# A change to a kernel

A Trainium2 kernel in raw Bass. Each change is traced through the code before it is run; then its result is given, and at the end why.

## The inputs

From the reference program:

~~~python
D_MODEL = 2048
BATCH = 1
SEQ = 256
DEPTH = 1
HG_HEADS = 8
HG_KDIM = 128
HG_VDIM = 128
HG_QF = HG_HEADS * HG_KDIM
HG_WIDTH = HG_HEADS * HG_VDIM
HG_CHUNK = 64
AT_HEADS = 16
AT_KV_HEADS = 2
AT_HEAD_DIM = 64
AT_GROUP = AT_HEADS // AT_KV_HEADS
AT_WIDTH = AT_HEADS * AT_HEAD_DIM
AT_KV_WIDTH = AT_KV_HEADS * AT_HEAD_DIM
WINDOW = 128
BLOCK = 128
D_FF = 4 * D_MODEL
EPS = 1e-6
SPLIT_SIZES = (HG_QF, HG_QF, HG_WIDTH, HG_WIDTH, AT_WIDTH, AT_KV_WIDTH, AT_KV_WIDTH, D_MODEL, D_MODEL)
D_IN = sum(SPLIT_SIZES)
N_DIFF_HEADS = 8
DIFF_QK_DIM = 64
DIFF_V_DIM = 2 * DIFF_QK_DIM
N_DSA_HEADS = 8
DSA_HEAD_DIM = 128
N_IDX_HEADS = 16
IDX_DIM = 64
INDEX_TOPK = 256
D_FF_2 = ((8 * D_MODEL // 3 + 255) // 256) * 256
ROPE_THETA = 500000.0
ROPE_FRACTION = 4
Q_BLOCK = 128
ADA_CHUNKS = 6
RMS_EPS = 1e-6
DIFF_Q = N_DIFF_HEADS * 2 * DIFF_QK_DIM
DIFF_K = N_DIFF_HEADS * 2 * DIFF_QK_DIM
DIFF_V = N_DIFF_HEADS * DIFF_V_DIM
DSA_Q = N_DSA_HEADS * DSA_HEAD_DIM
IDX_K = IDX_DIM
def setup_inputs(seed=0):
    out = dict(first_inputs(seed))
    for name, value in second_inputs(seed + 1).items():
        if name != "x":
            out[name + "_2"] = value
    return out
def setup_inputs(seed=0):
    import zlib
    import numpy as np
    out = dict(_drawn_inputs(seed))
    spreads = {}
    factors = {'q_norm': 3.48,
     'k_norm': 3.366,
     'sinks': 6.792,
     'g_attn_pre_2': 3.259,
     'g_attn_post_2': 4.676,
     'g_ffn_pre_2': 3.479,
     'g_ffn_post_2': 4.841,
     'lambda_q1_2': 64.0,
     'lambda_k1_2': 200.0,
     'lambda_q2_2': 4.103,
     'g_diff_sub_2': 5.543}
    for name, (base, spread) in spreads.items():
        noise = np.random.default_rng([zlib.crc32(name.encode()), seed]).standard_normal(out[name].shape)
        drawn = base * np.exp(spread * noise) if base else spread * noise
        out[name] = __import__('jax').numpy.asarray(drawn.astype(out[name].dtype))
    for name, factor in factors.items():
        out[name] = (out[name] * factor).astype(out[name].dtype)
    return out
~~~

## The kernel

This version passes the check below. Parts that the changes do not touch are left out, as marked.

~~~python
from contextlib import ExitStack
import numpy as np
import concourse.bass as bass
from concourse import mybir
F32 = mybir.dt.float32
F32R = mybir.dt.float32r
I32 = mybir.dt.int32
ACT = mybir.ActivationFunctionType
ALU = mybir.AluOpType
AX = mybir.AxisListType
P = 128
T = 256
D = 2048
ND = D // P
EPS = 1e-6
NEG = -1e30
TAKEN = -3e38
TOPK = 64
SC = 3 * P
QT = (slice(0, P), slice(P, SC))
# ... lines 21 to 23 left out
C_NMIX, C_NFFN, C_GAPRE, C_GAPOST, C_GFPRE, C_GFPOST, C_C, C_LB, C_HG, C_GD, C_QN, C_KN = (
# ... lines 25 to 30 left out
        self.panel = before.panel + sum(before.steps) if before else 0
        self.step = before.step + len(before.steps) if before else 0
        self.steps = steps
L1 = Layer(None, [4] * 11)
LGY = Layer(L1, [4, 2] * 8)
L4 = Layer(LGY, [4] * 4)
LF1 = Layer(L4, [4] * 32)
L7 = Layer(LF1, [4] * 11)
L8 = Layer(L7, [4] * 4)
LF2 = Layer(L8, ([4] * 12) * 2 + [4] * 6 + [3] * 4)
# ... lines 41 to 46 stand in the diff
N_SMALL = 10
def build(nc, x, norm_mix, w_in, lb_logits, hg_norm, q_norm, k_norm, sinks, w_hg_out, w_at_out,
          w_out, norm_ffn, w_up, w_down, c_2, positions_2, w_ada_2, b_ada_2, g_attn_pre_2,
# ... lines 50 to 52 left out
    xt_spill = nc.dram_tensor("xt_spill", (P, ND * T), F32, kind="Internal").ap()
    ctx = ExitStack()
    with ctx:
# ... lines 56 to 64 left out
        ada_acc = at("ada_acc", [P, 1024], F32, 120)
# ... lines 66 to 94 left out
        ada_ring1 = [ada_w[:, 0, :], ada_w[:, 1, :], ada_more1[:, 0, :], ada_more1[:, 1, :]]
        ada_ring2 = [ada_w[:, 0, :], ada_w[:, 1, :], ada_more2[:, 0, :], ada_more2[:, 1, :]]
        bada = cols[:, NCOL:NCOL + 96]
        csil = sm_cols[:, 0:16]
# ... lines 99 to 112 left out
        gf = sm_cols[:, 112:128]
# ... lines 114 to 145 left out
        ps = ctx.enter_context(nc.psum_tensor("ps", [P, 8, 512], F32))
        sems = {}
        def sem(name):
            if name not in sems:
                sems[name] = ctx.enter_context(nc.semaphore(name))
            return sems[name]
        raw_loaded = [sem(f"raw_loaded{i}") for i in range(RAW_SLOTS)]
# ... lines 153 to 159 stand in the diff
            v = w[0].rearrange("(k p) n -> p k n", p=P)
            return v[:, k0:k0 + (kt or v.shape[1]), :]
        win, win2 = kview(w_in), kview(w_in_2)
        G_HG, G_AT = 5376, 5376 + D
        @block.sync
        def _(sp):
            slots = raw[:].rearrange("p s (k n) -> p s k n", k=KT_PANEL)
            def load(p, slot, parts):
                sp.wait_ge(wl_ready, 2 * p + 2)
                for n, (c0, width, src) in enumerate(parts):
                    inc = 16 if n < len(parts) - 1 else PANEL_INC - 16 * n
# ... lines 171 to 176 stand in the diff
            with sp.Fori(0, 5) as i:
                for s in range(2):
                    for k in range(4):
                        load(8 * i + 4 * s + k, k, [(0, 512, win[:, 4 * k:4 * k + 4, bass.ds(1024 * i + 512 * s, 512)])])
# ... lines 181 to 187 stand in the diff
                        load(LGY.panel + 24 * i + 6 * s + k, (6 * s + k) % 4,
                             [(0, 256, ks(win, k)[:, :, bass.ds(n0 + G_HG, 256)]),
                              (256, 256, ks(win, k)[:, :, bass.ds(n0 + G_AT, 256)])])
                    for k in range(2):
# ... lines 192 to 197 stand in the diff
                with sp.Fori(0, steps // 2) as i:
                    for s in range(2):
                        for k in range(4):
# ... lines 201 to 206 stand in the diff
                for s in range(4):
# ... lines 208 to 218 stand in the diff
            wg, wu = kview(w_gate_2), kview(w_up_2)
            wd2 = w_down_2[0].rearrange("(k p) n -> p k n", p=P)
            with sp.Fori(0, 2) as c:
                for s in range(8):
                    for k in range(4):
# ... lines 224 to 233 stand in the diff
                    load(tail + 4 * s + k, k, [(0, 256, ks(wg, k)[:, :, 4096 + 256 * s:4352 + 256 * s]),
                                               (256, 256, ks(wu, k)[:, :, 4096 + 256 * s:4352 + 256 * s])])
            for s in range(4):
                for k in range(3):
                    load(tail + 24 + 3 * s + k, (3 * s + k) % 4,
                         [(0, 512, wd2[:, 32 + 4 * k:36 + 4 * k, 512 * s:512 * s + 512])])
            out_v = out[0].rearrange("(t p) d -> p t d", p=P)
            for q in range(4):
                sp.wait_ge(sem("out_rows"), 2 * q + 2)
                sp.dma_start(out_v[:, :, 512 * q:512 * q + 512], xout[:, :, 512 * q:512 * q + 512]
                             ).then_inc(sem("out_stored"), 16)
            sp.wait_ge(sem("out_stored"), 64)
# ... lines 246 to 254 left out
        NORM_FFN, NORM_A, NORM_MIXED, NORM_F, NORM_FF = range(5)
# ... lines 256 to 259 left out
        FILL_MIX, FILL_MIXED, FILL_FFN, FILL_A, FILL_ATT, FILL_F = range(6)
# ... lines 261 to 272 left out
        def vsems(name):
            return {s: sem(f"{name}_{s}") for s in (
                "scored", "masked", "peaked", "maxed", "expd", "weighted", "turned", "pt_ready", "mixed",
                "out_hi", "out_lo")}
        SWA = dict(groups=4, sm=smw1, pt=pt1, outs=4, tiles=2, free="out_lo", steps=9, s=vsems("swa"),
# ... lines 278 to 282 left out
        DIFF = dict(groups=4, sm=smw2, pt=pt2, outs=2, tiles=2, free="out_hi", steps=8, s=vsems("diff"),
# ... lines 284 to 288 left out
        DSA = dict(groups=2, sm=smw2, pt=pt2, outs=4, tiles=4, free="out_hi", steps=8, s=vsems("dsa"),
                   q=lambda g, m, qt: z[:, Z_SQ + 4 * g + m, qt * P:(qt + 1) * P],
                   k=lambda g, m: z[:, Z_SK, :],
                   v=lambda g, o, kt: vts[:, kt, :],
                   src=lambda o: o,
# ... lines 294 to 335 stand in the diff
                last = len(tiles) - 1
                for h in range(2 * panels):
                    slot = (2 * p + h) % WH_SLOTS
                    if split is not None:
                        pe.wait_ge(split[0], split[1] + 2 * h + 2)
                    pe.wait_ge(wl_ready, 2 * (p + dp) + h + 9)
                    for n, (c0, m) in enumerate(tiles):
                        b = bank(t, n)
                        for kk in range(2):
                            k = 2 * h + kk
                            end = k == 4 * panels - 1
                            x2 = rhs(n, k)
                            w0 = 512 * kk + c0
                            nc.tensor.matmul(ps[0:m, b, :], wh[:, slot, w0:w0 + m], x2, start=k == 0, stop=False)
                            mm = nc.tensor.matmul(ps[0:m, b, 0:T], wl[:, slot, w0:w0 + m], x2[:, 0:T],
                                                  start=False, stop=end)
# ... lines 352 to 358 stand in the diff
            def ada_sums(chunk, t, dt):
                pe.wait_ge(tile_summed, 4 * (t + dt) + 4)
                pe.wait_ge(ada_used, 16 * chunk + 20)
                for j in range(8):
                    mm = nc.tensor.matmul(ps[:, bank(t, 0), j:j + 1], ada_acc[:, j * P:(j + 1) * P], ones[:, 0:1],
                                          start=True, stop=True)
                mm.then_inc(ada_summed, 1)
            FULL = [(0, P), (P, P), (2 * P, P), (3 * P, P)]
            def from_hs(n, k):
# ... lines 368 to 370 left out
            def norm_sums(k, t):
                if k in AT_ONCE:
                    for j in range(4):
# ... lines 374 to 377 left out
                        mm.then_inc(sem("squares_read"), 1)
                else:
                    pe.wait_ge(tile_summed, 4 * t + 4)
# ... lines 381 to 388 left out
            def pair_sums(ns, b):
                for n in ns:
                    _, kind, row, _ = pair_norms[n]
# ... lines 392 to 474 left out
            pe.wait_ge(sem("hs_lo"), 8)
            for s in range(2):
                if s:
                    pe.wait_ge(sem("hs_lo"), ND)
                step(4 * s, 0, s, 0, FULL, from_hs, split=(sem("hs_lo"), 0) if s == 0 else None)
# ... lines 480 to 533 left out
            pe.wait_ge(tile_summed, 4 * LGY.step + 8)
# ... lines 535 to 555 left out
            attention(SWA)
            pe.wait_ge(SWA["s"]["out_lo"], 8)
            def from_heads(n, k):
                return (ohg if n < 2 else oat)[:, k, :]
# ... lines 560 to 572 stand in the diff
            def ffn_chunk(c, first=False):
                for s in range(4):
# ... lines 575 to 596 stand in the diff
                                 start=True, stop=True).then_inc(sem("rope_turned"), 1)
            def rope_turns(s):
                pe.wait_ge(tile_summed, 4 * (L7.step + s + 1) + 4)
                for j, r in enumerate(ropes_of(s)):
                    rope_turn(r, bank(L7.step + s + 1, 1 + j))
            for s in ROPE_STEPS:
# ... lines 603 to 611 stand in the diff
            for r in range(15, 18):
                pe.wait_ge(sem("rope_sin"), 15 if r < 17 else 16)
# ... lines 614 to 647 left out
            with pe.Fori(0, 2) as i:
                for s in range(2):
                    step(L8.panel + 4 * s, 8 * i, L8.step + s, 2 * i, FULL, from_hs,
                         split=(sem("hs_lo"), ND * FILL_ATT) if s == 0 else None)
            norm_sums(NORM_MIXED, LF2.step)
            pe.wait_ge(sem("rooted"), NORM_MIXED + 1)
            norm_sums(NORM_F, LF2.step)
            ff2_lo = sem("ff2_lo")
            with pe.Fori(0, 2) as c:
                for s in range(8):
                    step(LF2.panel + 4 * s, 48 * c, LF2.step + s, 12 * c, FULL, from_hs,
# ... lines 659 to 665 stand in the diff
                step(LF2.panel + 120 + 3 * s, 0, LF2.step + 30 + s, 0, FULL, from_ff, panels=3,
                     split=(ff2_lo, 32) if s == 0 else None)
# ... lines 668 to 676 left out
        def _(act):
            def feed(h, dp):
                if h >= N_HALVES:
                    return
                slot, q = (h // 2) % RAW_SLOTS, h % 2
                if q == 0:
                    act.wait_ge(raw_loaded[slot], PANEL_INC * (h // 8 + 1) + PANEL_INC // 4 * dp)
                act.wait_ge(half_used, h + 2 * dp + 1)
                nc.scalar.activation(wh[:, h % WH_SLOTS, :], raw[:, slot, HALF * q:HALF * (q + 1)], ACT.Copy
                                     ).then_inc(wh_ready, 1)
            def copy_halves(t, dt, p_end, dp, widths=(P, P, P, P)):
                last = len(widths) - 1
                for n, m in enumerate(widths):
                    if n < last:
                        act.wait_ge(tile_done, 3 * (t + dt) + n + 1)
                    else:
                        act.wait_ge(half_used, 2 * (p_end + dp) + 4)
                    act.wait_ge(tile_summed, 4 * (t + dt) + n + 5)
                    nc.scalar.activation(te[0:m, n, :], ps[0:m, bank(t, n), T:2 * T], ACT.Copy
                                         ).then_inc(half_copied, 1 if n < 3 and n < last else 4 - n)
            def square(k, j, ready, n):
                src, first, _, _ = norms[k]
                act.wait_ge(ready, n)
                if j >= 2:
                    if k in AT_ONCE:
                        act.wait_ge(sem("squares_read"), 4 * AT_ONCE.index(k) + j - 1)
# ... lines 703 to 707 left out
            def norm_root(k, t):
                if k in AT_ONCE:
                    act.wait_ge(sem("squares_read"), 4 * AT_ONCE.index(k) + 4)
                else:
                    act.wait_ge(sem("norm_summed"), AHEAD.index(k) + 1)
                nc.scalar.activation(rstd[:, 0, :], ps[:, bank(t, 0), 0:T], ACT.Sqrt, bias=eps, scale=1.0 / D
                                     ).then_inc(sem("rooted"), 1)
            def gain(k, j):
                if k not in RESIDUAL:
                    return
                src, first, col, _ = norms[k]
# ... lines 719 to 783 left out
                    for t in range(v["tiles"]):
# ... lines 785 to 836 left out
            def setup_funcs():
                act.wait_ge(sem("setup_values"), 1)
                nc.scalar.activation(csil, cols[:, C_C:C_C + ND], ACT.Silu).then_inc(sem("setup_funcs"), 1)
                nc.scalar.activation(lbc, lbc, ACT.Exp).then_inc(sem("setup_funcs"), 1)
                nc.scalar.activation(lame, lamd, ACT.Exp).then_inc(sem("setup_funcs"), 1)
# ... lines 842 to 856 left out
            def two_steps(lay, i):
                for s in range(2):
                    p, t = lay.panel + 4 * s, lay.step + s
                    for h in range(8):
                        feed(2 * p + h + 4, 8 * i)
                    copy_halves(t, 2 * i, p + 4, 8 * i)
# ... lines 863 to 923 left out
            def gates_and_outputs(s, i):
                p, t = LGY.panel + 6 * s, LGY.step + 2 * s
                for h in range(8):
                    feed(2 * p + h + 4, 12 * i)
                copy_halves(t, 4 * i, p + 4, 12 * i)
                for n in range(4):
                    act.wait_ge(tile_summed, 4 * (t + 4 * i) + n + 9)
                    nc.scalar.activation(gt[:, n, :], ts[:, n, :], ACT.Sigmoid).then_inc(sem("gate_ready"), 1)
                for h in range(4):
                    feed(2 * p + 12 + h, 12 * i)
                    if s == 7:
                        mixed_high(MIXED_EARLY[h])
                copy_halves(t + 1, 4 * i, p + 6, 12 * i)
# ... lines 937 to 971 left out
            last_steps(LF1.panel + 96 + 16, LF1.step + 28, NORM_A, sem("xt_updated"), 64)
            norm_root(NORM_A, L7.step)
            hs_high(FILL_A, shift=norms[NORM_A][3])
            with act.Fori(0, 3) as i:
                two_steps(L7, i)
            for s in ROPE_STEPS:
                for h in range(8):
                    feed(2 * (L7.panel + 4 * s) + h + 4, 0)
# ... lines 980 to 986 stand in the diff
                nc.scalar.activation(vtd[:, :, 2 * b:2 * b + 2, :],
                                     ps[:, 2 + b, :].rearrange("p (k h c) -> p k h c", k=2, h=2), ACT.Copy
# ... lines 989 to 1015 left out
            def gated(p, dp, t, dt, u):
                for h in range(8):
                    feed(2 * p + h + 4, dp)
                copy_halves(t, dt, p + 4, dp)
                for n in range(2):
                    act.wait_ge(tile_summed, 4 * (t + dt) + n + 9)
                    nc.scalar.activation(gt[:, n, :], ts[:, n, :], ACT.Silu).then_inc(sem("silu_ready"), 1)
                for n in range(2):
                    act.wait_ge(sem("ff2_value"), u[0] + u[1] + n + 1)
                    nc.scalar.activation(ff[:, u[2] + n, 0:T], ts[:, 2 + n, :], ACT.Copy).then_inc(sem("ff2_hi"), 1)
# ... lines 1026 to 1043 left out
        def _(dve):
# ... lines 1045 to 1050 left out
            def feed(h, dp):
                if h >= N_HALVES:
                    return
                slot, q = (h // 2) % RAW_SLOTS, h % 2
                dve.wait_ge(wh_ready, h + 2 * dp + 1)
                nc.vector.tensor_tensor(wl[:, h % WH_SLOTS, :], raw[:, slot, HALF * q:HALF * (q + 1)],
                                        wh[:, h % WH_SLOTS, :], ALU.subtract).then_inc(wl_ready, 1)
# ... lines 1058 to 1074 left out
                                                   op0=ALU.mult, op1=ALU.subtract).then_inc(sem("hs_lo"), 1)
# ... lines 1076 to 1087 left out
                dve.wait_ge(sem("rooted"), k + 1)
# ... lines 1089 to 1092 left out
                                        ).then_inc(sem("hs_lo"), 1)
            def norm_fill(k, fill):
                src, first, gain, _ = norms[k]
# ... lines 1096 to 1099 left out
                            dve.wait_ge(sem("hs_lo"), ND * fill + j - 3)
# ... lines 1101 to 1105 left out
            def norm_residual(k):
                src, first, _, _ = norms[k]
# ... lines 1108 to 1123 left out
            def pair_scale(ns, banks):
                for i, n in enumerate(ns):
                    t0, _, _, gain = pair_norms[n]
# ... lines 1127 to 1131 left out
            def attention(v, low=None, between=None, first=None):
                s, sm, outs = v["s"], v["sm"], v["outs"]
                def mask_and_max(g):
# ... lines 1135 to 1137 left out
                    for m in range(4):
                        dve.wait_ge(s["scored"], 4 * g + m + 1)
                        dst = sm[:, b, m, :]
                        if v is SWA:
                            slope = float(np.float32(2.0) ** np.float32(-8.0 * (4 * g + m + 1) / 16))
                            ins = nc.vector.scalar_tensor_tensor(out=dst, in0=mask[:], scalar=-slope, in1=ps[:, m, 0:SC],
                                                                 op0=ALU.mult, op1=ALU.add)
                        else:
                            scale, add = (0.125, mask) if v is DIFF else (float(P) ** -0.5, selm)
                            ins = nc.vector.scalar_tensor_tensor(out=dst, in0=ps[:, m, 0:SC], scalar=scale, in1=add[:],
# ... lines 1148 to 1150 left out
                    for qt in range(2):
                        ins = nc.vector.tensor_reduce(mx[:, b, :].rearrange("p (m a) -> p m a", a=2)[:, :, qt],
# ... lines 1153 to 1192 left out
                    for t in range(v["tiles"]):
                        i = v["tiles"] * g + t
# ... lines 1195 to 1233 left out
                                               op0=ALU.mult, op1=ALU.subtract).then_inc(sem("hs_lo"), 1)
# ... lines 1235 to 1244 left out
                dve.wait_ge(sem("setup_funcs"), 3)
# ... lines 1246 to 1273 left out
            def to_z(i, s, t):
                for n in range(4):
                    total(t, 2 * i, n, z[:, 8 * i + 4 * s + n, :])
# ... lines 1277 to 1286 left out
            def two_steps(lay, i, finish):
                for s in range(2):
                    p, t = lay.panel + 4 * s, lay.step + s
                    for h in range(8):
                        feed(2 * p + h + 4, 8 * i)
                    finish(i, s, t)
# ... lines 1293 to 1348 left out
            for i in range(10):
# ... lines 1350 to 1359 left out
                if 1 <= i <= 8:
                    h = i - 1
                    dve.wait_ge(sem("hg_kv"), 2 * h + 2)
                    for c in range(3):
                        kv = ps[:, 4 + h % 2, c * P:(c + 1) * P]
                        if c == 0:
                            ins = nc.vector.tensor_copy(st[:, h % 2, 0, :], kv)
                        else:
                            dve.wait_ge(sem("hg_state"), 3 * h + c)
                            ins = nc.vector.scalar_tensor_tensor(
                                out=st[:, h % 2, c, :], in0=st[:, h % 2, c - 1, :],
                                scalar=dl[:, h % 4, c:c + 1], in1=kv, op0=ALU.mult, op1=ALU.add)
                        ins.then_inc(sem("hg_state"), 1)
# ... lines 1373 to 1380 left out
            for j in range(4):
                o = z[:, Z_HI + 2 * j:Z_HI + 2 * j + 2, :]
                dve.wait_ge(sem("pair_normed"), j + 6)
                nc.vector.tensor_tensor(o, o, z[:, Z_HG + 2 * j:Z_HG + 2 * j + 2, :], ALU.mult
                                        ).then_inc(sem("hg_gated"), 1)
            for h in range(8):
                dve.wait_ge(sem("ohg_hi"), h + 1)
# ... lines 1388 to 1393 stand in the diff
                                        bada[:, bass.ds(8 * chunk, 8)], ALU.add).then_inc(ada_read, 1)
            def gates_and_outputs(s, i):
# ... lines 1396 to 1403 stand in the diff
                    if s == 7 and h >= 8:
                        mixed_low(MIXED_EARLY[h - 8])
                dve.wait_ge(sem("gate_ready"), 8 * i + 4 * s + 4)
                for n in range(4):
                    total(t + 1, 4 * i, n, ts[:, n, :])
                for n in range(4):
                    summed(t + 1, 4 * i, n)
                    nc.vector.tensor_tensor(ts[:, n, :], ts[:, n, :], gt[:, n, :], ALU.mult
                                            ).then_inc(sem("gated"), 1)
                for n in range(2):
                    dve.wait_ge(sem("gated"), 8 * i + 4 * s + n + 3)
                    nc.vector.tensor_tensor(z[:, 4 * i + 2 * s + n + Z_MIX, :], ts[:, n, :], ts[:, 2 + n, :],
                                            ALU.add).then_inc(sem("mixture"), 1)
            def mixed_low(tiles):
                for j in tiles:
                    dve.wait_ge(sem("hs_hi"), ND * FILL_MIXED + j + 1)
                    nc.vector.tensor_tensor(hs[:, j, T:2 * T], z[:, Z_MIX + j, :], hs[:, j, 0:T], ALU.subtract
                                            ).then_inc(sem("hs_lo"), 1)
# ... lines 1422 to 1428 left out
            def to_x(i, s, t):
                for n in range(4):
                    total(t, 2 * i, n, ts[:, n, :])
                for n in range(4):
                    summed(t, 2 * i, n)
                    x1 = xt[:, 8 * i + 4 * s + n, :]
                    nc.vector.tensor_tensor(x1, x1, ts[:, n, :], ALU.add).then_inc(sem("xt_updated"), 1)
            last_steps(L4.panel, NORM_FFN, lambda s: to_x(0, s, L4.step + s))
            def ffn_steps(c, steps, first=False):
                for s in steps:
# ... lines 1439 to 1446 stand in the diff
                            fold(NORM_A, s - 5)
                    for n in range(4):
                        total(t, 8 * c, n, ts[:, n, :])
                    if s < 4:
                        u = 4 * s
                        for n in range(4):
                            summed(t, 8 * c, n)
                            nc.vector.tensor_tensor(ts[:, n, :], ts[:, n, :], rstd[:, 0, :], ALU.mult
# ... lines 1455 to 1464 left out
                    else:
                        for n in range(4):
                            summed(t, 8 * c, n)
                            x1 = xt[:, 4 * (s - 4) + n, :]
                            nc.vector.tensor_tensor(x1, x1, ts[:, n, :], ALU.add).then_inc(sem("xt_updated"), 1)
            ffn_steps(0, range(8), first=True)
            with dve.Fori(1, 3) as c:
                ffn_steps(c, range(8))
            ffn_steps(3, range(8))
            def modulate(dst, m0, c0, one):
                link(nc.vector.scalar_tensor_tensor(out=dst, in0=mod[:, m0:m0 + ND], scalar=one,
                                                    in1=cols[:, c0:c0 + ND], op0=ALU.add, op1=ALU.mult))
# ... lines 1477 to 1484 stand in the diff
                if r >= 2:
                    dve.wait_ge(sem("rope_done"), r - 1)
                nc.vector.tensor_tensor(ts[:, 2 * (r % 2):2 * (r % 2) + n, :],
                                        ps[:, b, 0:n * T].rearrange("p (a t) -> p a t", a=n),
                                        trig[:, w, 1, :].unsqueeze(1).to_broadcast([P, n, T]), ALU.mult
# ... lines 1490 to 1493 left out
            def rope_add(r):
                t0, n, _ = ropes[r]
                dve.wait_ge(sem("rope_cos"), r + 1)
                nc.vector.tensor_tensor(z[:, t0:t0 + n, :], z[:, t0:t0 + n, :], ts[:, 2 * (r % 2):2 * (r % 2) + n, :],
                                        ALU.add).then_inc(sem("rope_done"), 1)
            for s in ROPE_STEPS:
# ... lines 1500 to 1507 stand in the diff
                        rope_add(ropes_of(s)[h - 5])
                for n in range(4 if s < 10 else 3):
# ... lines 1510 to 1513 left out
                if r > 15:
                    rope_add(r - 1)
# ... lines 1516 to 1523 stand in the diff
            for i in range(16):
                dve.wait_ge(sem("idx_relu"), i + 1)
                for qt in range(2):
                    if i:
                        dve.wait_ge(sem("idx_added"), 2 * i + qt - 1)
                    nc.vector.scalar_tensor_tensor(out=sc[:, QT[qt]], in0=rl[:, i % 4, QT[qt]],
                                                   scalar=iw[:, qt, i:i + 1], in1=sc[:, QT[qt]],
                                                   op0=ALU.mult, op1=ALU.add).then_inc(sem("idx_added"), 1)
            dve.wait_ge(sem("idx_added"), 32)
            picked = sem("picked")
            def pick(g):
                n = 8 * g
                for _ in range(TOPK // 8 // 4):
                    for find in (True, False):
                        for qt in range(2):
                            if n >= 2:
                                dve.wait_ge(picked, n - 1)
                            if find:
                                ins = nc.vector.max(m8[:, qt, :], sc[:, QT[qt]])
                            else:
                                ins = nc.vector.match_replace(sc[:, QT[qt]], m8[:, qt, :], sc[:, QT[qt]], TAKEN)
                            ins.then_inc(picked, 1)
# ... lines 1546 to 1557 left out
            for j in range(ND):
                dve.wait_ge(sem("hs_hi"), ND * FILL_ATT + j + 1)
                nc.vector.tensor_tensor(hs[:, j, T:2 * T], z[:, Z_DV + j, :], hs[:, j, 0:T], ALU.subtract
                                        ).then_inc(sem("hs_lo"), 1)
            last_steps(L8.panel, NORM_MIXED, lambda s: to_z(0, s, L8.step + s))
# ... lines 1563 to 1571 stand in the diff
                    dve.wait_ge(sem("silu_ready"), u[0] + u[1] + n + 1)
                    summed(t, dt, 2 + n)
                    nc.vector.tensor_tensor(ts[:, 2 + n, :], ts[:, 2 + n, :], gt[:, n, :], ALU.mult
                                            ).then_inc(sem("ff2_value"), 1)
                for n in range(2):
                    dve.wait_ge(sem("ff2_hi"), u[0] + u[1] + n + 1)
                    nc.vector.tensor_tensor(ff[:, u[2] + n, T:2 * T], ts[:, 2 + n, :], ff[:, u[2] + n, 0:T],
                                            ALU.subtract).then_inc(sem("ff2_lo"), 1)
            def accumulate(t, dt, s):
                for n in range(4):
                    total(t, dt, n, ts[:, n, :])
                for n in range(4):
                    summed(t, dt, n)
                    y = z[:, Z_FF2 + 4 * s + n, :]
                    nc.vector.tensor_tensor(y, y, ts[:, n, :], ALU.add).then_inc(sem("ff_added"), 1)
            with dve.Fori(0, 2) as c:
# ... lines 1588 to 1598 stand in the diff
            dve.wait_ge(sem("ff_added"), 48)
            norm_residual(NORM_FF)
# ... lines 1601 to 1649 left out
~~~

## The check

Each version is built for the chip and then run in the instruction-level simulator with its race detector on. The run must end, and the outputs must be finite and agree with the reference within bounds. A version can fail by a data race, a semaphore race, a deadlock, NaN or inf, wrong values, a read of memory that it has not written, or a refusal by the build. The simulator fills memory that was never written with NaN and refuses most reads of bytes that still belong to an earlier tile. The race detector takes semaphore waits and drains, with what follows from them, as order. Queue order serves between TensorE's matmuls and transposes, except in the row-tile case below; on another engine it does not order a compute instruction's write after an earlier compute instruction's read, whatever the distance. It also counts as data races, when nothing orders them, two engines on one PSUM bank and 32-partition quadrant, reads included; two matmuls from different row tiles of one tiling mode into one bank and quadrant; and two Pool instructions in which different Q7 cores both read or both write the same 16 partitions, the cores being counted from each operand's start partition. A wait on an engine's compute instruction covers its earlier compute instructions. Most reads of SBUF or PSUM bytes last written under another tensor's name are refused, padding included.

## Change 1, to the kernel above

~~~diff
--- before.py
+++ after.py
@@ -41,6 +41,7 @@
 N_PANELS = LF2.panel + sum(LF2.steps)
 N_HALVES = 2 * N_PANELS
 WH_SLOTS = 4
+ADA_HALVES = [{0: 0, 2: 1, 5: 2, 7: 3}, {0: 4, 2: 5, 5: 6, 7: 7}, {0: 8, 2: 9, 5: 10, 7: 11}, {0: 12, 1: 13, 2: 14, 3: 15}]
 RAW_SLOTS = 4
 PANEL_INC = 64
 N_VECTORS = 15
@@ -153,7 +154,7 @@
         wh_ready, wl_ready, half_used = sem("wh_ready"), sem("wl_ready"), sem("half_used")
         tile_done, half_copied, tile_summed = sem("tile_done"), sem("half_copied"), sem("tile_summed")
         ada_loaded = [sem(f"ada_loaded{i}") for i in range(4)]
-        ada_scaled, ada_used, ada_summed, ada_read = sem("ada_scaled"), sem("ada_used"), sem("ada_summed"), sem("ada_read")
+        ada_used, ada_summed, ada_read = sem("ada_used"), sem("ada_summed"), sem("ada_read")
         vectors_loaded, small_loaded, x_loaded = sem("vectors_loaded"), sem("small_loaded"), [sem("x_loaded0"), sem("x_loaded1")]
         block = ctx.enter_context(nc.Block())
         def kview(w, k0=0, kt=None):
@@ -171,6 +172,10 @@
                     sp.dma_start(slots[:, slot, :, c0:c0 + width], src).then_inc(raw_loaded[slot], inc)
             def ks(v, k):
                 return v[:, KT_PANEL * k:KT_PANEL * (k + 1)]
+            def ada_load(chunk, k, ring):
+                sp.wait_ge(ada_used, 16 * chunk + k + 1)
+                sp.dma_start(ring[k % 4], w_ada_2[0, k * P:(k + 1) * P, bass.ds(1024 * chunk, 1024)]
+                             ).then_inc(ada_loaded[k % 4], 16)
             for t in range(2):
                 sp.dma_start(xin[:, t, :], x[0, t * P:(t + 1) * P, :]).then_inc(x_loaded[t], 16)
             sp.wait_ge(vectors_loaded, 16 * N_VECTORS)
@@ -181,7 +186,7 @@
             for k in range(4):
                 load(40 + k, k, [(0, 256, ks(win, k)[:, :, 5120:5376])])
             whg, wat = (kview(w).rearrange("p k (c n) -> p k c n", n=256) for w in (w_hg_out, w_at_out))
-            with sp.Fori(0, 2) as i:
+            for i in range(2):
                 for s in range(4):
                     n0 = 1024 * i + 256 * s
                     for k in range(4):
@@ -192,6 +197,11 @@
                         load(LGY.panel + 24 * i + 6 * s + 4 + k, (6 * s + 4 + k) % 4,
                              [(0, 256, ks(whg, k)[:, :, bass.ds(4 * i + s, 1), :].rearrange("p k c n -> p k (c n)")),
                               (256, 256, ks(wat, k)[:, :, bass.ds(4 * i + s, 1), :].rearrange("p k c n -> p k (c n)"))])
+                    if (i, s) == (0, 3):
+                        sp.wait_ge(sem("swa_out_lo"), 8)
+                    if 3 <= 4 * i + s < 7:
+                        for k in range(4):
+                            ada_load(0, 4 * (4 * i + s - 3) + k, ada_ring1)
             sp.wait_ge(sem("swa_out_lo"), 8)
             sp.dma_start(xt[:].rearrange("p j t -> p (j t)"), xt_spill).then_inc(sem("xt_reloaded"), 16)
             def plain(lay, w, steps):
@@ -201,6 +211,7 @@
                             load(lay + 8 * i + 4 * s + k, k,
                                  [(0, 512, w[:, 4 * k:4 * k + 4, bass.ds(1024 * i + 512 * s, 512)])])
             plain(L4.panel, kview(w_out), 4)
+            sp.wait_ge(sem("hs_lo"), 2 * ND)
             wup = kview(w_up)
             wdn = w_down[0].rearrange("(k p) n -> p k n", p=P)
             with sp.Fori(0, 4) as c:
@@ -208,11 +219,19 @@
                     for k in range(4):
                         load(LF1.panel + 32 * c + 4 * s + k, k,
                              [(0, 512, ks(wup, k)[:, :, bass.ds(2048 * c + 512 * s, 512)])])
+                        ada_load(2 * c + 1, 4 * s + k, ada_ring2)
                 for s in range(4):
                     for k in range(4):
                         load(LF1.panel + 32 * c + 16 + 4 * s + k, k,
                              [(0, 512, wdn[:, bass.ds(16 * c + 4 * k, 4), 512 * s:512 * s + 512])])
-            plain(L7.panel, win2, 10)
+                        ada_load(2 * c + 2, 4 * s + k, ada_ring2)
+            for s in range(10):
+                for k in range(4):
+                    load(L7.panel + 4 * s + k, k, [(0, 512, ks(win2, k)[:, :, 512 * s:512 * s + 512])])
+                    if (s, k) == (2, 0):
+                        sp.wait_ge(sem("rooted"), 2)
+                    if 2 <= s <= 5:
+                        ada_load(9, 4 * (s - 2) + k, ada_ring1)
             for k in range(4):
                 load(L7.panel + 40 + k, k, [(0, 336, ks(win2, k)[:, :, 5120:5456])])
             plain(L8.panel, kview(w_o_2), 4)
@@ -224,10 +243,16 @@
                         load(LF2.panel + 48 * c + 4 * s + k, k,
                              [(0, 256, ks(wg, k)[:, :, bass.ds(2048 * c + 256 * s, 256)]),
                               (256, 256, ks(wu, k)[:, :, bass.ds(2048 * c + 256 * s, 256)])])
+                        if s and k < 2:
+                            if (s, k) == (1, 0):
+                                sp.wait_ge(sem("squares_read"), 4)
+                            ada_load(c + 10, 2 * s - 2 + k, ada_ring1)
                 for s in range(4):
                     for k in range(4):
                         load(LF2.panel + 48 * c + 32 + 4 * s + k, k,
                              [(0, 512, wd2[:, bass.ds(16 * c + 4 * k, 4), 512 * s:512 * s + 512])])
+                        if s == 0 and k < 2:
+                            ada_load(c + 10, 14 + k, ada_ring1)
             tail = LF2.panel + 96
             for s in range(6):
                 for k in range(4):
@@ -294,42 +319,9 @@
                    out=lambda g, o: ps[:, 4 + o, 0:T])
         def bank(t, n):
             return 4 * (t % 2) + n
-        @block.gpsimd
-        def _(pool):
-            pool.wait_ge(SWA["s"]["out_lo"], 8)
-            pool.wait_ge(tile_summed, 4 * LGY.step + 8)
-            def ada_load(chunk, k, ring):
-                pool.wait_ge(ada_used, 16 * chunk + k + 1)
-                pool.dma_start(ring[k % 4], w_ada_2[0, k * P:(k + 1) * P, bass.ds(1024 * chunk, 1024)]
-                               ).then_inc(ada_loaded[k % 4], 16)
-            def ada_chunk(chunk, ring):
-                for k in range(4):
-                    ada_load(chunk, k, ring)
-                for k in range(ND):
-                    w = ring[k % 4]
-                    pool.wait_ge(ada_loaded[k % 4], 64 * chunk + 16 * (k // 4 + 1))
-                    if k == 0:
-                        pool.wait_ge(ada_summed, chunk + 1)
-                    nc.gpsimd.tensor_tensor(w if k else ada_acc[:], w, csil[:, k:k + 1].to_broadcast([P, 1024]),
-                                            ALU.mult).then_inc(ada_scaled if k else ada_used, 1)
-                    if k:
-                        pool.wait_ge(ada_scaled, 15 * chunk + k)
-                        pool.wait_ge(ada_used, 16 * chunk + k + 4)
-                        nc.gpsimd.tensor_tensor(ada_acc[:], ada_acc[:], w, ALU.add).then_inc(ada_used, 1)
-                    if k + 4 < ND:
-                        ada_load(chunk, k + 4, ring)
-            pool.wait_ge(sem("setup_funcs"), 3)
-            with pool.Fori(0, 2) as chunk:
-                ada_chunk(chunk, ada_ring1)
-            pool.wait_ge(sem("hs_lo"), ND * (FILL_MIXED + 1))
-            with pool.Fori(2, 10) as chunk:
-                ada_chunk(chunk, ada_ring2)
-            pool.wait_ge(sem("rooted"), NORM_A + 1)
-            with pool.Fori(10, 12) as chunk:
-                ada_chunk(chunk, ada_ring1)
         @block.tensor
         def _(pe):
-            def step(p, dp, t, dt, tiles, rhs, panels=4, split=None, ada=None, ada_before=None, between=None):
+            def step(p, dp, t, dt, tiles, rhs, panels=4, split=None, ada=None, ada_at=5, ada_before=None, between=None):
                 if ada_before is not None:
                     pe.wait_ge(ada_read, ada_before)
                 pe.wait_ge(tile_summed, 4 * (t + dt) + 4)
@@ -352,7 +344,7 @@
                         if h == 2 * panels - 1 and n < last:
                             mm.then_inc(tile_done, 1 if n < last - 1 else 4 - last)
                     mm.then_inc(half_used, 1)
-                    if ada is not None and h == panels - 1:
+                    if ada is not None and h == ada_at:
                         ada_sums(ada, t + 1, dt)
                     if between is not None and h == panels - 1:
                         between()
@@ -560,13 +552,13 @@
             def gates_and_outputs(s, i, ada=None, ada_before=None):
                 p, t = LGY.panel + 6 * s, LGY.step + 2 * s
                 step(p, 12 * i, t, 4 * i, FULL, from_hs, ada_before=ada_before)
-                step(p + 4, 12 * i, t + 1, 4 * i, FULL, from_heads, panels=2, ada=ada)
+                step(p + 4, 12 * i, t + 1, 4 * i, FULL, from_heads, panels=2, ada=ada, ada_at=1)
             with pe.Fori(0, 2) as i:
                 for s in range(2):
                     gates_and_outputs(s, i)
             for s in range(4, 8):
-                gates_and_outputs(s, 0, ada={4: 0, 7: 1}.get(s), ada_before=1 if s == 5 else None)
-            pe.wait_ge(ada_read, 2)
+                gates_and_outputs(s, 0, ada=0 if s == 7 else None)
+            pe.wait_ge(ada_read, 1)
             for s in range(4):
                 step(L4.panel + 4 * s, 0, L4.step + s, 0, FULL, from_hs,
                      split=(sem("hs_lo"), ND * FILL_MIXED) if s == 0 else None)
@@ -575,22 +567,21 @@
                     if first and s == 1:
                         pe.wait_ge(sem("rooted"), NORM_FFN + 1)
                     step(LF1.panel + 4 * s, 32 * c, LF1.step + s, 8 * c, FULL, from_hs,
-                         ada=2 * c + 2 if s == 3 else None,
+                         ada=2 * c + 1 if s == 3 else None,
                          split=(sem("hs_lo"), ND * FILL_FFN) if first and s == 0 else None,
                          between=(lambda: norm_sums(NORM_FFN, LF1.step + 1)) if first and s == 0 else None)
                 for s in range(4):
                     step(LF1.panel + 16 + 4 * s, 32 * c, LF1.step + 4 + s, 8 * c, FULL, from_ff,
                          split=(sem("ff_lo"), 16 * c) if s == 0 else None,
-                         ada=2 * c + 3 if s == 3 else None, ada_before=2 * c + 3 if s == 0 else None)
-                pe.wait_ge(ada_read, 2 * c + 4)
+                         ada=2 * c + 2 if s == 3 else None, ada_before=2 * c + 2 if s == 0 else None)
+                pe.wait_ge(ada_read, 2 * c + 3)
             ffn_chunk(0, first=True)
             with pe.Fori(1, 4) as c:
                 ffn_chunk(c)
             norm_sums(NORM_A, L7.step)
-            with pe.Fori(0, 3) as i:
-                for s in range(2):
-                    step(L7.panel + 4 * s, 8 * i, L7.step + s, 2 * i, FULL, from_hs,
-                         split=(sem("hs_lo"), ND * FILL_A) if s == 0 else None)
+            for s in range(6):
+                step(L7.panel + 4 * s, 0, L7.step + s, 0, FULL, from_hs,
+                     split=(sem("hs_lo"), ND * FILL_A) if s == 0 else None, ada=9 if s == 5 else None)
             def rope_turn(r, b):
                 t0, n, w = ropes[r]
                 nc.tensor.matmul(ps[:, b, 0:n * T], rot[:, w, :], z[:, t0:t0 + n, :].rearrange("p a t -> p (a t)"),
@@ -603,9 +594,8 @@
                 if s > 6:
                     pe.wait_ge(sem("rope_sin"), 3 * (s - 6))
                 step(L7.panel + 4 * s, 0, L7.step + s, 0, FULL if s < 10 else FULL[:2] + [(2 * P, 80)], from_hs,
-                     ada={6: 10, 10: 11}.get(s), ada_before=11 if s == 7 else None,
+                     ada_before=10 if s == 6 else None,
                      between=lambda s=s: rope_turns(s))
-            pe.wait_ge(ada_read, 12)
             pe.wait_ge(tile_summed, 4 * L8.step + 8)
             nc.tensor.matmul(ps[:, 7, 0:T], dup[0:64, 0, :], z[0:64, Z_IKW, :], start=True, stop=True
                              ).then_inc(sem("keys_doubled"), 1)
@@ -659,7 +649,8 @@
                          split=(sem("hs_lo"), ND * FILL_F) if s == 0 else None)
                 for s in range(4):
                     step(LF2.panel + 32 + 4 * s, 48 * c, LF2.step + 8 + s, 12 * c, FULL, from_ff,
-                         split=(ff2_lo, 16 * c) if s == 0 else None)
+                         split=(ff2_lo, 16 * c) if s == 0 else None, ada=c + 10 if s == 1 else None,
+                         ada_before=c + 11 if s == 2 else None)
             for s in range(6):
                 step(LF2.panel + 96 + 4 * s, 0, LF2.step + 24 + s, 0, FULL, from_hs)
             for s in range(4):
@@ -980,7 +971,7 @@
                 copy_halves(L7.step + s, 0, L7.panel + 4 * s + 4, 0, widths=(P,) * 4 if s < 10 else (P, P, 80))
             keys_out(Z_IK, 1, 2)
             act.dma_start(mask[:], k_causal).then_inc(sem("causal_loaded"), 16)
-            act.wait_ge(ada_read, 12)
+            act.wait_ge(ada_read, 10)
             act.dma_start(spread[:], k_spread).then_inc(sem("spread_loaded"), 16)
             for b in range(4):
                 act.wait_ge(sem("v_turned"), b + 2)
@@ -1388,6 +1379,16 @@
                 nc.vector.tensor_tensor(ohg[:, h, T:2 * T], z[:, Z_HI + h, :], ohg[:, h, 0:T], ALU.subtract
                                         ).then_inc(sem("ohg_lo"), 1)
             attention(SWA, oat)
+            def ada_add(chunk, k, ring):
+                dve.wait_ge(ada_loaded[k % 4], 64 * chunk + 16 * (k // 4 + 1))
+                if k == 0:
+                    dve.wait_ge(ada_summed, chunk + 1)
+                    ins = nc.vector.tensor_scalar(ada_acc[:], ring[0], csil[:, 0:1], None, ALU.mult)
+                else:
+                    dve.wait_ge(ada_used, 16 * chunk + k + 4)
+                    ins = nc.vector.scalar_tensor_tensor(out=ada_acc[:], in0=ring[k % 4], scalar=csil[:, k:k + 1],
+                                                         in1=ada_acc[:], op0=ALU.mult, op1=ALU.add)
+                ins.then_inc(ada_used, 1)
             def ada_close(chunk, t):
                 dve.wait_ge(ada_summed, chunk + 2)
                 nc.vector.tensor_tensor(mod[:, bass.ds(8 * chunk, 8)], ps[:, bank(t, 0), 0:8],
@@ -1396,8 +1397,10 @@
                 p, t = LGY.panel + 6 * s, LGY.step + 2 * s
                 for h in range(12):
                     feed(2 * p + h + 4, 12 * i)
-                    if s in (4, 7) and h == 10:
-                        ada_close(0 if s == 4 else 1, t + 2)
+                    if s >= 4 and h in (1, 3, 5, 7):
+                        ada_add(0, 4 * (s - 4) + h // 2, ada_ring1)
+                    if (s, h) == (7, 10):
+                        ada_close(0, t + 2)
                     if h == 7:
                         for n in range(4):
                             total(t, 4 * i, n, ts[:, n, :])
@@ -1439,8 +1442,10 @@
                     p, t = LF1.panel + 4 * s, LF1.step + s
                     for h in range(8):
                         feed(2 * p + h + 4, 32 * c)
-                        if s % 4 == 3 and h == 5:
-                            ada_close(2 * c + 2 + s // 4, t + 1)
+                        if h in ADA_HALVES[s % 4]:
+                            ada_add(2 * c + 1 + s // 4, ADA_HALVES[s % 4][h], ada_ring2)
+                        if s % 4 == 3 and h == 7:
+                            ada_close(2 * c + 1 + s // 4, t + 1)
                         if first and (s, h) == (0, 6):
                             rstd_of(NORM_FFN)
                         if isinstance(c, int) and c == 3 and s >= 6 and h == 4:
@@ -1477,8 +1482,14 @@
             dve.wait_ge(ada_read, 4)
             modulate(a1, 16, C_GAPRE, 1.0)
             norm_fill(NORM_A, FILL_A)
-            with dve.Fori(0, 3) as i:
-                two_steps(L7, i, to_z)
+            for s in range(6):
+                for h in range(8):
+                    feed(2 * (L7.panel + 4 * s) + h + 4, 0)
+                    if s >= 2 and h in ADA_HALVES[s - 2]:
+                        ada_add(9, ADA_HALVES[s - 2][h], ada_ring1)
+                    if (s, h) == (5, 7):
+                        ada_close(9, L7.step + s + 1)
+                to_z(0, s, L7.step + s)
             def rope_parts(r, b):
                 t0, n, w = ropes[r]
                 dve.wait_ge(sem("rope_turned"), r + 1)
@@ -1500,8 +1511,6 @@
                 t = L7.step + s
                 for h in range(8):
                     feed(2 * (L7.panel + 4 * s) + h + 4, 0)
-                    if s in (6, 10) and h == 4:
-                        ada_close(10 if s == 6 else 11, t + 1)
                     if 4 <= h <= 6:
                         rope_parts(ropes_of(s)[h - 4], bank(t + 1, h - 3))
                     if 5 <= h <= 7:
@@ -1516,8 +1525,6 @@
             rope_add(17)
             modulate(a2, 64, C_GFPRE, 1.0)
             modulate(ga, 32, C_GAPOST, 0.0)
-            dve.wait_ge(ada_read, 12)
-            modulate(gf, 80, C_GFPOST, 0.0)
             dve.wait_ge(sem("causal_loaded"), 16)
             link(nc.vector.tensor_copy(sc[:], mask[:]))
             dve.wait_ge(sem("v_ready"), 7)
@@ -1563,9 +1570,11 @@
             link(nc.vector.memset(z[:, Z_FF2:Z_FF2 + ND, :], 0.0))
             norm_residual(NORM_MIXED)
             norm_fill(NORM_F, FILL_F)
-            def gated(p, dp, t, dt, u):
+            def gated(p, dp, t, dt, u, ada=None):
                 for h in range(8):
                     feed(2 * p + h + 4, dp)
+                    if ada is not None and h in (2, 5):
+                        ada_add(ada[0], ada[1] + h // 5, ada_ring1)
                 for n in range(4):
                     total(t, dt, n, ts[:, n, :])
                 for n in range(2):
@@ -1588,11 +1597,17 @@
                 for s in range(12):
                     p, t = LF2.panel + 4 * s, LF2.step + s
                     if s < 8:
-                        gated(p, 48 * c, t, 12 * c, (16 * c, 2 * s, 2 * s))
+                        gated(p, 48 * c, t, 12 * c, (16 * c, 2 * s, 2 * s), ada=(c + 10, 2 * s - 2) if s else None)
                     else:
                         for h in range(8):
                             feed(2 * p + h + 4, 48 * c)
+                            if s == 8 and h in (2, 5):
+                                ada_add(c + 10, 14 + h // 5, ada_ring1)
+                            if (s, h) == (9, 7):
+                                ada_close(c + 10, t + 1)
                         accumulate(t, 12 * c, s - 8)
+            dve.wait_ge(ada_read, 12)
+            modulate(gf, 80, C_GFPOST, 0.0)
             for s in range(6):
                 gated(LF2.panel + 96 + 4 * s, 0, LF2.step + 24 + s, 0, (32, 2 * s, 2 * s))
             last_steps(LF2.panel + 120, NORM_FF, lambda s: accumulate(LF2.step + 30 + s, 0, s), halves=6)
~~~

### Trace

1. Hunks in order.
 - `ADA_HALVES`: per-step map from half h to ada tile k (0..15), constants only.
 - `ada_scaled` dropped.
 - SP gains `ada_load`: waits `ada_used >= 16*chunk+k+1`, fills `ring[k % 4]`, increments `ada_loaded[k % 4]` by 16.
 - The LGY load loop becomes Python, with chunk 0 loads for 4i+s = 3..6.
 - `hs_lo >= 2*ND` is awaited before LF1. LF1 loads chunks 1..8 on `ada_ring2`; L7 loads chunk 9 on ring1 after `rooted >= 2`; LF2 loads chunks 10, 11 on ring1 after `squares_read >= 4`.
 - The Pool block goes.
 - PE: `ada_at`, renumbered chunks and `ada_read` waits.
 - ACT: `ada_read` 12 becomes 10.
 - DVE: `ada_add` does the multiply-add, `ada_close` moves, `modulate(gf...)` moves after the LF2 loop.

2. Counting `ada_used`. The old loads waited `16*chunk+k+1` and old adds `16*chunk+k+4`; `ada_sums` waits `16*chunk+20`. With 16 increments per chunk, the end of chunk 0 is base+16 = 20, so the base is 4. Load (0,0) needs 1, met by base 4; load (0,4) needs 5, met by the add of k=0. Add k=1 needs 5, the count after add 0. Add k=15 needs 19; sums need 20. The base increments are in unseen lines, as in the passing text (`ada_used`, `ada_summed` base 1: sums of chunk 0 wait nothing on it, add k=0 of chunk 0 waits `ada_summed >= 1`). Consistent.

3. `ada_loaded` counts. Add (chunk,k) waits `64*chunk + 16*(k//4+1)`. Four loads per slot per chunk give 64 per chunk. Is one semaphore shared by two in-flight DMAs? Load k+4 waits the add of k, which waited the whole of load k; so one in flight. Closed by `sp.wait_ge(ada_used, 16*chunk+k+1)`: for k=4, value 5, that is add 0 done.

4. Chunk 0 schedule. SP after panels of LGY step 4i+s=3 emits loads k=0..3; at 4: k=4..7; 5: 8..11; 6: 12..15. DVE at s=4, h=1,3,5,7 adds k=0..3; s=7: 12..15. Load k=4 at SP place 4 comes after step-4 panels (6 of them), waits add 0 at step 4 h=1. Does DVE's step 4 h=1 need later SP work? `feed(2*p+h+4)` runs 4 halves, two panels, ahead. At h=7 the half is 2p+11, panel p+5, the last of step 4: before the wait. h=8 onward needs panel p+6, which is in step 5, after loads k=4..7 whose waits need adds 0..3 at h ≤ 7, and those adds precede h=8. Add 3 at h=7 comes after feed 2p+11, loaded already. Loads 4..7 wait `ada_used` 5..8, counts after adds 0..3. No cycle.

5. Does the slot wait `wl_ready` in `load(p)` block SP ahead of DVE's demand? It waits `2*p+2`, which with a base of 8 (PE waits `2p+h+9`) is panel p-4's two halves: 2(p-4)+2+8 = 2p+2. Loading panel p+5 needs panel p+1 fed. Fine; raw is four panels deep. The SP wait `swa_out_lo >= 8` sits at (0,3), after step-3 panels; DVE produces `out_lo` in `attention(SWA, oat)` or a following role before LGY. DVE attention precedes `gates_and_outputs`, and the existing later wait has the same value. DVE steps 0..3 do not lie before it in a cycle.

6. PE for chunk 0: step s=7, t+1, panels=2, ada_at=1; `ada_sums(0, t+2)` after h=1 of the second step. It waits `tile_summed >= 4*(t+2)+4`, i.e. tile step t index: the totals of step t (7's gates). Step t+1 already waited `4*(t+1)+4`. Each step adds 4 with base 8: step t' needs t'-2 summed, so `4*(t+2)+4` means step t summed. DVE totals step t at h==7, ahead of h=8..11, and add 15 at (7, h=7) is before it or just after feed. Does PE at h=1 of step t+1 need DVE h? It needs half 2p+8+1, fed at DVE h=5 (2p+h+4). The totals of step t need PE's step t finished: done. Next DVE h=8 feeds 2p+12, needing ACT's `half_used >= 2p+9` or so: PE half 2p+8 or earlier, which precedes the sums at 2p+9. Feed at h=9 needs half 2p+9 of PE; the `half_used` increment comes before `ada_sums` in text. At h=10 feed needs 2p+10's use by PE, i.e. after the sums: `act.wait_ge(half_used, h+1)` with h = 2p+14, slot reuse of 2p+10. PE's half 2p+10 runs after the sums, which need only add 15 and totals, both at h=7. No cycle. `ada_close` at h=10 waits `ada_summed >= 2`; met.

7. Bank question: sums go to `bank(t+2,0)`, the same parity as step t's banks, already summed; ACT's copy of the T:2T half precedes the totals through the copied wait. The next step of that parity is L4.step, guarded by `pe.wait_ge(ada_read, 1)`. Closed.

8. LF1, c: PE step s=3 runs with `ada_at=5`: `ada_sums(2c+1, t+1, 8c)` after h=5, needing `ada_used >= 16*(2c+1)+20`, all 16 adds of the chunk. DVE's last add of that chunk, k=15, is at s=3, h=3 (`{0: 12, 1: 13, 2: 14, 3: 15}`). Before it DVE feeds 2p+7, needing PE use of 2p+3. Fine. Sums wait `tile_summed >= 4*(t+1)+4`: step t-1 summed, before DVE's step 3. Close at h=7 feeds 2p+11, needing PE's use of 2p+7, after the sums. Its bank is parity t+1; the next step s=4 has `ada_before=2c+2`, count after closing chunk 2c+1. The second chunk closes to 2c+3, awaited at the end. Matches.

9. SP in LF1: `ada_load(2c+1, 4s+k)` follows panel 4s+k. Load k' ≥ 4 waits add k'-4. At s=1,k=0: panel p+4 loaded, then waits add 0 at DVE s=0 h=0: fine. s=1,k=1: needs add 1, at s=0 h=2. s=1,k=2: after panel p+6, needs add 2 at s=0 h=5, feeding up to 2p+9 = panel p+4. k=3: add 3 at h=7, feed 2p+11 = panel p+5. All loaded. For s=2, k=0 panel p+8 before add 4 at s=1 h=0. For s=3, same shape. Next chunk s=4, k=0: `ada_load(2c+2, 0)` waits `16*(2c+2)+1`: add (2c+1, 12) at s=3 h=0; k=3 needs add 15 at h=3. No cycle.

10. Does add availability cycle with SP? Add k'=4s+j at step s is loaded with panel 4s+j of that step. DVE at s=0 h=0 needs load 0 after panel 0: done early. s=3, h=3: add 15 needs the load following panel p3+3; feed at h=3 needs panel p3+3 (2p+7). SP reaching load 15 needs only add 11, at step 2 h=7, and earlier. Panel p3+3 needs wl of panel p3-1, fed at step 2 h=3. Fine.

11. Ring2 entry: the old Pool wait was `hs_lo >= ND*(FILL_MIXED+1)` = 16*2 = 32 = 2*ND. Same value. Is it reached without SP progressing past L4? SP has loaded all L4 panels; the fill of FILL_MIXED partly occurs at LGY s=7 and after. Loads for LF1 start after. DVE feeds of L4's last step need LF1 panels, after `hs_lo`. No cycle. Bytes of `ada_more2` are on unseen lines, but the guard is the former one.

12. L7: ring1 for chunk 9 waits `rooted >= 2` instead of the old guard for chunk 10, `NORM_A + 1` = 2, same value. SP reaches this at (2,0) after panel 8 of L7. `norm_root(NORM_A)` by ACT needs no L7 panel 8+: DVE feeds at LF1's end need panels 0,1 only. Chunk 9 slot reuse by loads after chunk 8 (ring2) waits `ada_used`, and slots 0,1 are shared: fine. Adds run at s=2..5 with `ADA_HALVES[s-2]`; load j at L7 step 2 is after panel 8+j. Same shape as step 9. PE `ada=9` at s=5: sums at h=5, tile t+1; close at h=7 of s=5. `ada_before=10` at s=6. Closed.

13. L7 unrolled: `split=(sem("hs_lo"), ND * FILL_A) if s == 0` holds for step 0 alone, where before it held at each i's s=0, harmless. ACT keeps `act.Fori(0, 3)` with `two_steps`; same counts. Who reads `mod` from chunk 9? The `mod` index is 8*chunk: chunk 9 writes 72..79, chunks 10, 11 write 80..95. `modulate(a2, 64...)` covers 64..79, chunks 8, 9; `ga` 32..47; `gf` 80..95 after `ada_read >= 12`. DVE `modulate(a2)` reads mod from the close of chunk 9 on the same engine; is there a semaphore wait? The removed `dve.wait_ge(ada_read, 12)` came after a2 and ga even before. Chunk 9's completion: PE waits `ada_read >= 10` at s=6 and later DVE waits on PE products follow from it. Ordered transitively. FILL_A's shift reading columns 0..15 and a1 of 16..31 has `ada_read >= 4`, chunks 0..3. Fine.

14. NORM shifts for FILL_F need chunks 6, 7 (48..63), early. `gf` is used at NORM_FF residual, after the new modulate. Link ordering of `gf`: `link` is unseen in body, but it gives an increment and wait chain of its own, and `norm_residual` is later. Any ACT reader of gf, `gain(NORM_FF, j)`, waits on an unseen semaphore. `gain(k, j)` is ACT's multiply for residual norms and must follow the modulate; lines 719 on are left out. If ACT runs it after `ff_added` counts for NORM_FF's tiles (after the last steps), the ff_added increments on DVE follow the modulate, and a wait on an engine's compute instruction covers its earlier compute instructions.

15. The ACT wait `act.wait_ge(ada_read, 10)` guards the DMA into `spread`. Why was it 12? `spread` presumably lies over something the ada machinery used: a ring or `ada_acc` at 120. Now chunks 10, 11 run later, during LF2, writing ring1 slots and `ada_acc` again after L7. Does anything between overlay those bytes? The `spread` load waited for the ada work to finish, so `spread` (or what it lands on) shares bytes with `ada_acc`, `ada_w` or `ada_more1`; the declarations, lines 64 to 94, are left out. The SP guard for reuse is `squares_read >= 4` at LF2 (s,k) = (1,0): PE having read the squares of NORM_F (AT_ONCE's first), past the DSA attention, hence past the spread readers. `ada_acc` is written by add k=0 after those loads, on DVE after L8. A read of bytes last written under another tensor's name does not arise there: `ada_acc` is fully rewritten by `tensor_scalar` at k=0, and ring slots by DMA.

16. Is `csil` still intact in LF2? It is `sm_cols[:, 0:16]`; `bada` is `cols[:, NCOL:NCOL+96]`; `ones` must persist. `gf = sm_cols[:, 112:128]` is a different range. Pool formerly read csil until L7 s=10. Overlays of `cols` or `sm_cols` are not printed; C_GFPOST in `cols` was last read at L7's end and now is read after LF2's loop. `gain` uses these later parts only as `gf`. The printed lines show no writer of cols.

17. LF2 deadlock check, c=0. SP at s=1: k=0 waits `squares_read >= 4` after panel 4, then load 0, k=1 load 1; s=2: loads 2, 3; s=3: load 4 waits add 0 at DVE s=1 h=2 (`ada[1] + h//5`, 2s-2 = 0; h=5 gives 1). s=8 equivalent (second loop s=0): loads 14, 15 with k<2; DVE s=8 h=2, 5 adds 14, 15. Load 2s-2 at step s waits add 2s-6, of step s-2. Add at step s, h=2 needs the load after panel 4s: earlier than panel 4s+3 fed at h=2. No cycle. Next, c=1 load 0 waits `16*11+1` = 177, count after chunk 10's add k=12 (4+160+13 = 177), at s=7. Good.

18. `squares_read >= 4` in a cycle with SP? NORM_F squares are read by PE at `norm_sums(NORM_F, LF2.step)` before LF2 step 0; panels 0..3 and 4 are loaded before SP blocks. L8's last feeds need LF2 panels 0,1. No cycle. Is index 0 of AT_ONCE NORM_F? AT_ONCE is unseen; norms in it each add 4; if NORM_FFN or NORM_A were in it the count would be met earlier. AHEAD holds the others: NORM_FFN, NORM_A and so on take the tile_summed branch. PE order calls `norm_sums(NORM_MIXED, ...)`, then waits `rooted` NORM_MIXED+1, then NORM_F. AT_ONCE beginning with NORM_F fits, since NORM_A and NORM_MIXED have `last_steps` ahead, and `rooted` for NORM_A follows `last_steps`' squares.

19. LF2 PE: `ada=c+10` at second-loop s=1 (LF2 step 9), sums after h=5 at `t+1`, needing adds through 15 at step 8: done. `tile_summed >= 4*(t+1)+4+48c`: step 8 accumulated, before DVE step 9. Close at step 9 h=7, feeding 2p+11, needing PE use of 2p+7. `ada_before=c+11` at step 10: chunk 10 makes ada_read 11. Banks: t+1 = step 10's parity, last used by step 8, summed. Closed.

20. Operand legality. `nc.vector.tensor_scalar(ada_acc[:], ring[0], csil[:, 0:1], None, ALU.mult)`: fp32 SBUF tensors with a [P,1] scalar, 128 partitions. `scalar_tensor_tensor` in place over `ada_acc`, same start partition 0. Legal. In-place with `in1=ada_acc`: element for element. DVE reads of `ada_acc` written by the previous add are waited with `16*chunk+k+4`. Add k=0 overwrites `ada_acc` read by PE in the previous chunk: waits `ada_summed >= chunk+1`. `chunk` as a loop value inside `ada_loaded` waits `64*chunk`: register arithmetic, `2 * c + 1 + s // 4` as before. `isinstance(c, int)` stays.

21. First read of `csil` by DVE: after `dve.wait_ge(sem("setup_funcs"), 3)` in setup. First ring1 write: guarded by `swa_out_lo` at 8 as Pool was; Pool also waited `tile_summed >= 4*LGY.step + 8`, one step into LGY. SP now lacks that wait in words, for ring1 bytes or `ada_acc`. Load 0 follows `load` of step 3's panels, whose waits `wl_ready >= 2p+2` with p = LGY.panel+23 cover DVE feeding half 2(p-4)+1, i.e. feed in step 3, issued after DVE's totals of step 0 in program order. DVE's `tile_summed` increments of earlier steps precede that `wl_ready` increment, so the wait covers them. Closed.

22. The remaining SP overlay: `xt` reload follows as before. `swa_out_lo` at (0,3) repeats harmlessly. Pool having no block is allowed if unused; unseen lines could use it, though its only block was this one.

23. Weighing: waits, counts, banks and slots close. The riskiest new access is chunk 10/11's write of ring1 and `ada_acc` in LF2, after DSA and `spread` used shared memory; `sp.wait_ge(sem("squares_read"), 4)` closes the ring part, while whether `ff`, `xout` or `gt` overlie ring1 or `ada_acc` by then rests on unprinted declarations. In particular `xout` is written only in the tail, after `ada_read` 12. A second exposure is `gf` read by ACT under an unseen wait. The forecast is a pass, with a race on an overlay as the chief alternative.

Verdict before the run: it passes the check (chance of passing: 66 in 100).

### Result

The version passed the check. It also gave the right result on a Trainium2 chip.

## Why change 1 passed

A near version deadlocked:

~~~text
DeadlockException: Deadlock detected!
simulate(): machine quiescent with 47 timeline(s) still parked — deadlock:
  core 0 I-1207: parked on SemWait { wait: SyncWait { sync_type: semaphore, id: 114, ant_name: Some("ada_used"), wait_mode: sem_ge_imm, wait_value: Some(149), wait_reg: None }, receive_overhead_ns: 0 }
  core 0 I-16791: parked on SemWait { wait: SyncWait { sync_type: semaphore, id: 101, ant_name: Some("raw_loaded1"), wait_mode: sem_ge_reg, wait_value: None, wait_reg: Some("Activation_tmp_16778") }, receive_overhead_ns: 4 }
[cut]
~~~

From that version to this one (the hunks that bear on the fault; 6 others are left out):

~~~diff
--- before.py
+++ after.py
@@ -229,8 +229,8 @@
                 for k in range(4):
                     load(L7.panel + 4 * s + k, k, [(0, 512, ks(win2, k)[:, :, 512 * s:512 * s + 512])])
-                    if (s, k) == (1, 0):
+                    if (s, k) == (2, 0):
                         sp.wait_ge(sem("rooted"), 2)
-                    if 1 <= s <= 4:
-                        ada_load(9, 4 * (s - 1) + k, ada_ring1)
+                    if 2 <= s <= 5:
+                        ada_load(9, 4 * (s - 2) + k, ada_ring1)
             for k in range(4):
                 load(L7.panel + 40 + k, k, [(0, 336, ks(win2, k)[:, :, 5120:5456])])
~~~

The easiest place to break is where SP, which issues panels and ada tiles in one program order, waits on `ada_used`. The rule comes from the code: `ada_load` waits `16 * chunk + k + 1`, so from k = 4 it needs DVE's add of k - 4, and DVE reaches that add only after feeding halves of later panels.

In the near version `ada_load(9, 4 * (s - 1) + k, ada_ring1)` put load 4 at s = 2, k = 0, right after L7 panel 8. It needs 16*9+5 = 149, the value of I-1207, which is likely this SP load. Add 0 stands in DVE's step 2, h = 0. But `feed(2 * (L7.panel + 4 * s) + h + 4, 0)` at step 1, h = 6 already wants half 18, panel 9, slot 1, which SP issues only after the wait. I-16791, on `raw_loaded1`, fits ACT waiting for that panel.

Here `if 2 <= s <= 5:` with `4 * (s - 2) + k` puts load 4 after panel 12. Add 0 needs feeds up to half 20, panel 10. Loads 5, 6 and 7 follow panels 13, 14 and 15; adds 1, 2 and 3 need panels 11, 12 and 13. All are already issued, so no cycle forms.

The trace in hindsight. Step 12 decided it, by carrying over step 9's count; it did not count L7's own halves, but they agree.

False:
- Step 6, "needs ACT's `half_used >= 2p+9` or so": `half_used, h + 2 * dp + 1` with h = 2p+12 gives 2p+13. PE's half 2p+8 is right.
- Step 21, "feed in step 3": half 2(LGY.panel+19)+1 is fed at step 2, h = 11.
- Step 21, "one step into LGY": `4 * LGY.step + 8` means everything before LGY summed. Its closure still holds.

Steps 14, 15, 16 and 18 rested on left-out lines or a guess: gf's reader, overlays of `spread` and rings, writers of `cols`, and `AT_ONCE`. The pass shows no fault there in this run.

To carry over. When loads gated on a consumer's progress join a queue that also issues that consumer's other input, count for each gated load which panels the awaited add's preceding feeds need, and check that all are issued before the wait.
